# A change to a kernel

A Trainium2 kernel in Tile. Each change is traced through the code before it is run; then its result is given, and at the end why.

## The inputs

From the reference program:

~~~python
D_MODEL = 1024
BATCH = 1
SEQ = 512
DEPTH = 1
CTX_LEN = 256
GRID_W = 64
CHUNK = 64
EPS = 1e-6
GLA_HEADS = 4
GLA_DK = 64
GLA_DV = 128
GLA_INNER = GLA_HEADS * GLA_DV
GLA_RANK = 16
GLA_GATE_NORM = 16.0
SSD_HEADS = 8
SSD_P = 64
SSD_N = 64
SSD_GROUPS = 2
SSD_INNER = SSD_HEADS * SSD_P
SSD_CONV_DIM = SSD_INNER + 2 * SSD_GROUPS * SSD_N
CONV_K = 3
D_MIX = GLA_INNER + SSD_INNER
D_FF = -(-8 * D_MODEL // (3 * 256)) * 256
PROJ_SIZES = (GLA_HEADS * GLA_DK, GLA_HEADS * GLA_DK, GLA_INNER, GLA_INNER, 2 * GLA_RANK,
              SSD_INNER, SSD_CONV_DIM, 2 * SSD_HEADS)
D_IN_PROJ = sum(PROJ_SIZES)
PROJ_SPLITS = tuple(int(s) for s in np.cumsum(PROJ_SIZES)[:-1])
DEPTH_2 = 2
N_BRANCH = 4
BRANCH_WIDTH = 256
HEAD_DIM = 64
N_HEADS = BRANCH_WIDTH // HEAD_DIM
MLA_Q_RANK = 256
MLA_KV_RANK = 128
MLA_NOPE_DIM = 64
MLA_ROPE_DIM = 32
MLA_V_DIM = BRANCH_WIDTH // N_HEADS
ROPE_BASE = 10000.0
CONV_CH = BRANCH_WIDTH
CONV_WIDTH = 31
FORGET_BIAS_INIT = 3.0
TOP_K = 2
def setup_inputs(seed=0):
    out = dict(first_inputs(seed))
    for name, value in second_inputs(seed + 1).items():
        if name != "x":
            out[name + "_2"] = value
    return out
def setup_inputs(seed=0):
    import zlib
    import numpy as np
    out = dict(_drawn_inputs(seed))
    spreads = {}
    factors = {'conv_b': 4.02,
     'gla_bg_f': 2.769,
     'gla_bg_b': 2.969,
     'b_gate_2': 8.0,
     'b_forget_2': 56.232,
     'mla_q_norm_2': 8.0,
     'mla_kv_norm_2': 8.0,
     'conv_b_2': 6.546,
     'conv_ln_g_2': 7.291,
     'conv_ln_b_2': 8.0,
     'b_router_group_2': 4.623,
     'b_router_expert_2': 6.121}
    for name, (base, spread) in spreads.items():
        noise = np.random.default_rng([zlib.crc32(name.encode()), seed]).standard_normal(out[name].shape)
        drawn = base * np.exp(spread * noise) if base else spread * noise
        out[name] = jnp.asarray(drawn.astype(out[name].dtype))
    for name, factor in factors.items():
        out[name] = (out[name] * factor).astype(out[name].dtype)
    return out
~~~

## The kernel

This version passes the check below. Parts that the changes do not touch are left out, as marked.

~~~python
from contextlib import ExitStack, nullcontext, nullcontext
import numpy as np
import concourse.bass as bass
import concourse.tile as tile
from concourse import mybir
F32 = mybir.dt.float32
F32R = mybir.dt.float32r
BF = mybir.dt.bfloat16
I32 = mybir.dt.int32
AF = mybir.ActivationFunctionType
OP = mybir.AluOpType
AX = mybir.AxisListType.X
PSUM = bass.MemoryType.PSUM
DRAM = bass.MemoryType.DRAM
D = 1024
T = 512
# ... lines 17 to 24 left out
class Cols:
    def __init__(self):
        self.at = {}
        self.parts = []
        self.n = 0
    def add(self, name, a):
        a = np.ascontiguousarray(a)
        self.at[name] = self.n
        self.parts.append(a)
        self.n += a.shape[-1]
def per_part(v):
    return np.asarray(v).reshape(-1, 128).T
# ... lines 37 to 41 left out
def pack(i):
# ... lines 43 to 46 left out
    a["cT"] = np.ascontiguousarray(np.stack([per_part(i["c"][0]), per_part(i["c_ctx"])], axis=2))
# ... lines 48 to 50 left out
    q, k, v, r, lr, z, xbc, dt = np.split(wi, np.cumsum([256, 256, 512, 512, 32, 512, 768])[:7], axis=2)
    lrdt = np.concatenate([lr, dt], axis=2)
# ... lines 53 to 55 left out
    wg = np.zeros((32, 512), np.float32)
    wg[0:16, 0:256] = i["gla_wg_f"][0]
    wg[16:32, 256:512] = i["gla_wg_b"][0]
    a["wg"] = wg
# ... lines 60 to 62 left out
    a["wff"] = flat([np.concatenate([wgt[:, :, 128 * f:128 * f + 128], wup[:, :, 128 * f:128 * f + 128]], axis=2)
                     for f in range(NFT)])
    wd = kpack(i["w_down"][0])
    a["wdn"] = flat([wd[:, 11 * s + k0:11 * s + k1, 512 * h:512 * h + 512]
                     for s in range(2) for h in range(2) for k0, k1 in ((0, 4), (4, 8), (8, 11))])
    C0, C1, C2 = consts()
    V = C1
    V.add("bmod", per_part(i["b_mod"][0]))
    V.add("nmix", per_part(i["norm_mix_pre"][0]))
    V.add("nffn", per_part(i["norm_ffn_pre"][0]))
    cw = i["conv_w"][0].reshape(9, 768)
    V.add("convw", np.concatenate([per_part(cw[t]) for t in range(9)], axis=1))
    V.add("convb", per_part(i["conv_b"][0]))
    V.add("bgf", per_part(i["gla_bg_f"][0]))
    V.add("bgb", per_part(i["gla_bg_b"][0]))
    V.add("gnorm", per_part(i["gla_norm"][0]))
    V.add("snorm", per_part(i["ssd_norm"][0]))
    V = C2
    for l in range(2):
        g = lambda n: i[n + "_2"][l]
        w = kpack(g("w_in"))
        cq, ckv, kr, sb, cv, fx, ff, gt = np.split(w, np.cumsum([256, 128, 32, 768, 512, 768, 4])[:7], axis=2)
        swp = lambda m: np.concatenate([m[..., 16:], m[..., :16]], axis=-1)
        units = [cq]
        units += [np.concatenate([cv[:, :, 128 * f:128 * f + 128], cv[:, :, 256 + 128 * f:384 + 128 * f]], axis=2) for f in range(2)]
        units += [np.concatenate([ckv, kr, swp(kr), ff], axis=2)]
        units += [x[:, :, 256 * n:256 * n + 256] for x in (sb, fx) for n in range(3)]
        a[f"win{l}"] = flat(units)
        a[f"wgt{l}"] = flat([gt[:, :, 1024 * n + 256 * d:1024 * n + 256 * d + 256] for n in ORDER for d in range(4)])
# ... lines 92 to 95 left out
        a[f"mla{l}"] = np.ascontiguousarray(np.concatenate(
            [np.concatenate([un, ur.reshape(128, 2, 128), swp(ur).reshape(128, 2, 128)], axis=2).reshape(128, 1024),
             uk[..., :64].reshape(128, 256), uk[..., 64:].reshape(128, 256)], axis=1)).reshape(-1)
# ... lines 99 to 102 left out
        a[f"wr{l}"] = np.ascontiguousarray(np.concatenate([kpack(g("w_router_group")), kpack(g("w_router_expert"))], axis=2))
        ge = np.concatenate([g("w_exp_gate").reshape(32, 8, 128, 256), g("w_exp_up").reshape(32, 8, 128, 256)], axis=3)
        a[f"weg{l}"] = np.ascontiguousarray(ge.transpose(0, 2, 1, 3)).reshape(32, 128, 4096)
        de = g("w_exp_down").reshape(32, 2, 128, 1024)
        a[f"wed{l}"] = np.ascontiguousarray(de.reshape(32, 2, 128, 2, 512).transpose(0, 2, 3, 1, 4)).reshape(32, 128, 2048)
        V.add(f"bgate{l}", per_part(g("b_gate")))
        V.add(f"cw{l}", np.concatenate([per_part(g("conv_w")[t]) for t in range(31)], axis=1))
        V.add(f"cb{l}", per_part(g("conv_b")))
        V.add(f"cg{l}", per_part(g("conv_ln_g")))
        V.add(f"cbb{l}", per_part(g("conv_ln_b")))
        V.add(f"cn{l}", per_part(np.concatenate([g("mla_q_norm"), g("mla_kv_norm")])))
        bf = np.zeros((128, 1), np.float32)
        bf[64:68, 0] = g("b_forget")
        V.add(f"bf{l}", bf)
    a["pos"] = i["positions_2"].reshape(T)
    for n, c in enumerate((C0, C1, C2)):
        a[f"cst{n}"] = np.ascontiguousarray(np.concatenate(c.parts, axis=1))
    R = Cols()
    R.add("alog", np.concatenate([i["a_log_f"][0], i["a_log_b"][0]]))
    R.add("dtb", np.concatenate([i["dt_bias_f"][0], i["dt_bias_b"][0]]))
    R.add("dskip", i["d_skip"][0])
    R.add("nmixp", i["norm_mix_post"][0])
    R.add("nffnp", i["norm_ffn_post"][0])
    R.add("bmod", i["b_mod"][0])
    for l in range(2):
        for n in ("ln1_g", "ln1_b", "ln2_g", "ln2_b"):
            R.add(f"{n}{l}", i[n + "_2"][l])
        R.add(f"br{l}", np.concatenate([i["b_router_group_2"][l], i["b_router_expert_2"][l]]))
    a["rows"] = np.concatenate(R.parts)
    return a, (C0, C1, C2), R
def consts():
# ... lines 134 to 137 left out
    C0.add("ident", (r == c).astype(f))
    C0.add("ones", np.ones((128, 128), f))
# ... lines 140 to 149 left out
    C1.add("selb", np.repeat(s[:, :1], 128, axis=1))
    C1.add("hm", np.stack([(p < 64), (p >= 64)], axis=1).astype(f))
# ... lines 152 to 160 left out
class K:
    def __init__(self, tc, aps, out, C, R, dbg=None):
# ... lines 163 to 168 left out
        self.wsp = self.es.enter_context(tc.tile_pool(name="wsp", bufs=6))
# ... lines 170 to 174 left out
    def dump(self, name, ap):
        if self.dbg is not None and name in self.dbg:
            self.nc.gpsimd.dma_start(self.dbg[name], ap)
    def flat_ap(self, name, off, p, n):
        t = self.i[name]
        return bass.AP(tensor=t.tensor, offset=t.offset + off, ap=[[n, p], [1, n]])
    def load(self, name, off, n):
        R = self.wraw.tile([128, 2048], F32, name="R")
        self.last = self.nc.sync.dma_start(R[:, :n], self.flat_ap(name, off, 128, n))
        return R
    def row(self, name, off, n, p=128):
        t = self.i["rows"]
        return bass.AP(tensor=t.tensor, offset=t.offset + self.R.at[name] + off, ap=[[0, p], [1, n]])
    def consts(self, n, pool):
        t = pool.tile([128, self.C[n].n], F32, name=f"ct{n}")
        self.nc.gpsimd.dma_start(t, self.i[f"cst{n}"])
        for name, a in self.C[n].at.items():
            self.ct[name] = t, a
    def vec(self, name, c=0, n=1):
        t, a = self.ct[name]
        return t[:, a + c:a + c + n]
    def con(self, name, n=128):
        return self.vec(name, 0, n)
    def split(self, ap, n, lo=None):
        nc = self.nc
        H = self.wsp.tile([128, 512], F32R, name="H")
        L = self.wsp.tile([128, 512], F32R, name="L")
        nc.scalar.copy(H[:, :n], ap)
        (lo or nc.vector).tensor_sub(L[:, :n], ap, H[:, :n])
        return H, L
    def mm3(self, out, aH, aL, bH, bL, first, last):
        mm = self.nc.tensor.matmul
        mm(out, aH, bH, start=first, stop=False)
        mm(out, aH, bL, start=False, stop=False)
        mm(out, aL, bH, start=False, stop=last)
    def held(self, R, kt, w, WH, WL, lo=None):
# ... lines 211 to 213 left out
        for k0 in range(0, kt, hk):
            s = slice(k0, min(kt, k0 + hk))
            nc.scalar.copy(WH[:, s], v[:, s])
            (lo or nc.vector).tensor_sub(WL[:, s], v[:, s], WH[:, s])
        return [(WH[:, k], WL[:, k]) for k in range(kt)]
    def halves(self, R, kt, w, lo=None):
        v = R[:, :kt * w].rearrange("p (k w) -> p k w", w=w)
        hk = 512 // w
        res = []
        for k0 in range(0, kt, hk):
            k1 = min(kt, k0 + hk)
            H, L = self.split(R[:, k0 * w:k1 * w], (k1 - k0) * w, lo and lo[k0 // hk])
            Hv, Lv = (t[:, :(k1 - k0) * w].rearrange("p (k w) -> p k w", w=w) for t in (H, L))
            res += [(Hv[:, k - k0], Lv[:, k - k0]) for k in range(k0, k1)]
        return res
    def o1(self, R, kt, w, cts, toks, alloc, evac, lo=None):
        self.o1_s(self.halves(R, kt, w, lo), kt, cts, toks, alloc, evac)
    def o1_s(self, ks, kt, cts, toks, alloc, evac):
        for ci, (c0, m) in enumerate(cts):
            ps = alloc(ci)
            for k in range(kt):
                H, L = ks[k]
                for (xH, xL), t0, n, o in toks[ci] if isinstance(toks, dict) else toks:
                    self.mm3(ps[:m, o:o + n], H[:, c0:c0 + m], L[:, c0:c0 + m],
                             xH[:, k, t0:t0 + n], xL[:, k, t0:t0 + n], k == 0, k == kt - 1)
            evac(ci, ps)
    def o2a(self, R, kt, w, tts, alloc, evac, lo=None):
        self.o2a_s(self.halves(R, kt, w, lo), kt, tts, alloc, evac, 0, w)
    def o2a_s(self, ks, kt, tts, alloc, evac, c0, n):
        for (xH, xL), t, to in tts:
            ps = alloc(to)
            s = slice(t * 128, t * 128 + 128)
            for k in range(kt):
                H, L = ks[k]
                self.mm3(ps[:, :n], xH[:, k, s], xL[:, k, s], H[:, c0:c0 + n], L[:, c0:c0 + n], k == 0, k == kt - 1)
            evac(to, ps)
    def o2b(self, name, off, kts, xH, xL, kbase, alloc, evac):
# ... lines 251 to 253 left out
        for n in kts:
            R = self.load(name, off, n * 512)
            off += 128 * n * 512
            for H, L in self.halves(R, n, 512):
                for tt in range(4):
                    s = slice(tt * 128, tt * 128 + 128)
                    self.mm3(ps[tt], xH[:, kbase + k, s], xL[:, kbase + k, s], H, L, k == 0, k == nk - 1)
# ... lines 261 to 266 left out
        for k, (H, L) in enumerate(ks, k0):
# ... lines 268 to 283 left out
class Mod:
    def __init__(self, k, bank):
        self.k, self.bank = k, bank
    def unit(self, u):
# ... lines 288 to 291 left out
        for kt in range(8):
            g = kt % 4
            nc.tensor.matmul(p[32 * g:32 * g + 32, :256], k.SC[:, kt, :], Rv[:, kt, :], start=kt < 4, stop=kt >= 4)
        row = k.wsp.tile([128, 512], F32, name="row", tag="H")[:, :256]
        nc.scalar.copy(row, p[:, :256])
        return row
    def cols(self, us, between=None):
        k, nc = self.k, self.k.nc
        rows = []
# ... lines 301 to 305 left out
        for n, row in enumerate(rows):
# ... lines 307 to 318 left out
    def rowvec(self, u0, post, M, n0):
        k, nc = self.k, self.k.nc
        for n in (n0,):
# ... lines 322 to 325 left out
            row = self.unit(u)
# ... lines 327 to 331 left out
def block1_start(k):
    tc, nc = k.tc, k.nc
    V, A, G = nc.vector, nc.scalar, nc.gpsimd
    i = k.i
    xtp = k.xtp
    hH, hL = k.pair()
    cH = xtp.tile([128, 8, TC], F32R, name="cH")
    cL = xtp.tile([128, 8, TC], F32R, name="cL")
    with ExitStack() as es:
        P = lambda name, bufs, **kw: es.enter_context(tc.tile_pool(name=name, bufs=bufs, reuse_waits="tile", **kw))
# ... lines 342 to 370 left out
        for kt in range(8):
            p = pp.tile([128, TA], F32, name="bk2", bufs=3)
            for t in range(6):
                nc.tensor.transpose(p[:, t * 128:t * 128 + 128], xin[t][:, kt * 128:kt * 128 + 128], k.con("ident"))
# ... lines 375 to 385 left out
def block1_mixer(k, hl, hc):
    tc, nc = k.tc, k.nc
    V, A, G = nc.vector, nc.scalar, nc.gpsimd
    mm = nc.tensor.matmul
    i = k.i
    ident = k.con("ident")
    with ExitStack() as es:
        P = lambda name, bufs, **kw: es.enter_context(tc.tile_pool(name=name, bufs=bufs, reuse_waits="tile", **kw))
# ... lines 394 to 425 left out
        with ExitStack() as e2:
# ... lines 427 to 433 left out
            wg = ep.tile([32, 512], F32, name="wg")
# ... lines 435 to 568 left out
            rt = k.xtp.tile([128, 4, 512], F32, name="rt", tag="cH")
# ... lines 570 to 587 left out
        et = one.tile([128, 2, 2, 6], F32, name="et")
# ... lines 589 to 597 left out
        for ft in range(2):
# ... lines 599 to 601 left out
            for d in range(2):
# ... lines 603 to 633 left out
                c0, c1 = (4, 5) if d == 0 else (5, 4)
# ... lines 635 to 639 left out
            for hh in range(2):
                s = slice(64 * hh, 64 * hh + 64)
                pd = [rb(), rb()]
# ... lines 643 to 691 left out
        k.xr = k.es.enter_context(tc.tile_pool(name="xrp", bufs=1, side="right", reuse_waits="tile")).tile([128, 4, D], F32, name="xr")
# ... lines 693 to 771 left out
            py = ps.tile([128, 512], F32, name="py", bufs=2)
# ... lines 773 to 793 left out
        for kt in range(8):
            p = rb()
            src = rt if kt < 4 else zt
            c0 = 128 * (kt % 4)
# ... lines 798 to 803 left out
def block1_tail(k, oH, oL):
    tc, nc = k.tc, k.nc
    V, A, G = nc.vector, nc.scalar, nc.gpsimd
    i = k.i
    xr = k.xr
    with ExitStack() as es:
        es.enter_context(k.mpool)
        P = lambda name, bufs, **kw: es.enter_context(tc.tile_pool(name=name, bufs=bufs, reuse_waits="tile", **kw))
# ... lines 812 to 814 left out
        ident = k.con("ident")
# ... lines 816 to 818 left out
        def evac(half, first=True, last=True):
            def f(t, p):
                o = y[:, t, 512 * half:512 * half + 512]
                if first:
                    A.copy(o, p)
                else:
                    V.tensor_tensor(o, o, p, op=OP.add)
                if last:
                    A.activation(junk, o, AF.Square, accum_out=sq[:, t, half:half + 1])
# ... lines 828 to 835 left out
        def residual(t, M):
            rs = sums(t, sq[:, t, 1:2], sq[:, t, 0:1], 1e-6)
            V.scalar_tensor_tensor(y[:, t], y[:, t], rs, M, op0=OP.mult, op1=OP.mult)
            V.tensor_add(xr[:, t], xr[:, t], y[:, t])
# ... lines 840 to 842 left out
        ks = []
        for n in range(2):
            R = k.load("wout", off, 2048)
            off += 128 * 2048
            with tc.issue_after(k.mark.ins):
                ks += k.held(R, 4, 512, uH[:, 4 * n:4 * n + 4], uL[:, 4 * n:4 * n + 4], G)
# ... lines 849 to 851 left out
        def turn(g):
            for kt in range(8):
# ... lines 854 to 856 left out
                for j in range(2):
                    nc.tensor.transpose(o[:, 128 * j:128 * j + 128], y[:, 2 * g + j, 128 * kt:128 * kt + 128], ident)
# ... lines 859 to 863 left out
        for t in range(4):
            k.mul_res(ps4[t], oH, oL, t, ks, 0, 8)
            evac(1)(t, ps4[t])
            residual(t, k.M2)
            for h in range(2):
                A.activation(junk, xr[:, t, 512 * h:512 * h + 512], AF.Square, accum_out=sx[:, t, h:h + 1])
            A.activation(y[:, t], xr[:, t], AF.Copy, scale=sums(t, sx[:, t, 1:2], sx[:, t, 0:1], 1e-6))
        k.dump("x1", xr)
        first = [k.load("wff", f * 128 * 2048, 2048) for f in range(2)]
        w0 = [k.xtp.tile([128, 8, 256], F32R, name=n) for n in ("cH", "cL")]
        first = [k.held(first[0], 8, 256, *w0), k.halves(first[1], 8, 256)]
        fps = [[bank(), bank()] for f in range(2)]
        for g in range(2):
            turn(g)
            s = slice(256 * g, 256 * g + 256)
            for f in range(2):
                for ci in range(2):
                    for kt in range(8):
                        H, L = first[f][kt]
                        c = slice(128 * ci, 128 * ci + 128)
                        k.mm3(fps[f][ci][:, s], H[:, c], L[:, c], fH[:, kt, s], fL[:, kt, s], kt == 0, kt == 7)
        off = 0
        for s in range(2):
            for f in range(11):
                got = {}
                def ev(ci, p, f=f, got=got):
# ... lines 890 to 893 left out
                    else:
                        h = two.tile([128, T], F32, name="hh")
                        V.tensor_tensor(h, got["g"], p, op=OP.mult)
                        A.copy(uH[:, f], h)
# ... lines 898 to 907 left out
        ks = []
        for m in (4, 4, 3):
            R = k.load("wdn", off, m * 512)
            off += 128 * m * 512
            ks.append(k.held(R, 4, 512, *w0) if len(ks) == 1 else k.halves(R, m, 512))
        ps4 = [bank() for t in range(4)]
        for kk in range(4):
            for t in range(4):
                k.mul_res(ps4[t], uH, uL, t, ks[0][kk:kk + 1], kk, 11)
        for t in range(4):
            k.mul_res(ps4[t], uH, uL, t, ks[1] + ks[2], 4, 11)
            evac(1, False)(t, ps4[t])
            residual(t, k.M5)
        k.dump("xb1", xr)
class LN:
# ... lines 923 to 929 left out
    def half(self, t, h):
# ... lines 931 to 933 left out
        k.nc.vector.bn_stats(self.st[t][:, h], k.xr[:, t, 512 * h:512 * h + 512])
    def finish(self, t):
        k, nc = self.k, self.k.nc
        V, A, G = nc.vector, nc.scalar, nc.gpsimd
        small = lambda name, n=1: k.small.tile([128, n], F32, name=name, bufs=4)
        v, w, r, n = small("lnv"), small("lnw"), small("lnr"), small("lnn")
        st = self.st.pop(t)
        if self.junk is None:
            mv = small("bmv", 2)
            V.bn_aggr(mv, st)
            V.tensor_scalar(v, mv[:, 1:2], 1e-5, None, op0=OP.add)
            V.tensor_scalar(w, v, -0.5, None, op0=OP.mult)
            V.tensor_scalar(n, mv[:, 0:1], -1.0, None, op0=OP.mult)
        else:
            V.tensor_scalar(n, st[:, 0:1], st[:, 1:2], -1.0 / D, op0=OP.add, op1=OP.mult)
            for h in range(2):
                A.activation(self.junk, k.xr[:, t, 512 * h:512 * h + 512], AF.Square, bias=n, accum_out=st[:, 2 + h:3 + h])
            V.tensor_scalar(st[:, 2:3], st[:, 2:3], D * 1e-5, None, op0=OP.add)
            V.tensor_scalar(v, st[:, 3:4], st[:, 2:3], 1.0 / D, op0=OP.add, op1=OP.mult)
            V.tensor_scalar(w, st[:, 3:4], st[:, 2:3], -0.5 / D, op0=OP.add, op1=OP.mult)
        k.rsqrt1(r, v, w)
        V.tensor_mul(n, n, r)
        for h in range(2):
            x = k.xr[:, t, 512 * h:512 * h + 512]
            A.activation(x, x, AF.Identity, bias=n, scale=r)
            E = G if h and t < self.np else V
            E.tensor_mul(x, x, self.g[h])
            E.tensor_add(x, x, self.b[h])
def rope_tables(k):
    nc = k.nc
    V, A, G = nc.vector, nc.scalar, nc.gpsimd
    cos, sin = k.cos, k.sin
    w = k.big([4, 512])
    zero, pi, a, n = w[:, 0], w[:, 1].bitcast(I32), w[:, 2], w[:, 3]
    G.memset(zero, 0.0)
    for yd in k.yd:
        for j in range(2):
            G.dma_start(yd[T * j:T * j + T].rearrange("(p a) (b d) -> p (a b) d", p=128, d=512),
                        zero[:, None, :].to_broadcast([128, 8, 512]))
    t = k.i["pos"]
    G.dma_start(pi, bass.AP(tensor=t.tensor, offset=t.offset, ap=[[0, 128], [1, T]]))
    V.tensor_copy(a, pi)
    V.tensor_scalar(a, a, k.con("invf", 1), None, op0=OP.mult)
    V.tensor_scalar(n, a, float(1.0 / (2 * np.pi)), 12582912.0, op0=OP.mult, op1=OP.add)
    V.tensor_scalar(n, n, 12582912.0, None, op0=OP.subtract)
# ... lines 979 to 987 left out
    V.tensor_scalar(sin, sin, k.con("sgn", 1), None, op0=OP.mult)
    V.tensor_scalar(a, a, float(np.pi / 2), None, op0=OP.add)
    V.tensor_scalar(n, a, float(np.pi), None, op0=OP.is_gt)
# ... lines 991 to 993 left out
    V.tensor_copy(k.strib, k.con("stri"))
    V.tensor_copy(k.oneb, k.con("ones"))
def transposed_split(k, bank, xH, xL, t):
    nc = k.nc
    for h in range(2):
        p = bank()
        for c in range(4):
            nc.tensor.transpose(p[:, 128 * c:128 * c + 128], k.xr[:, t, 512 * h + 128 * c:512 * h + 128 * c + 128],
                                k.con("ident"))
        pv = p.rearrange("p (c t) -> p c t", c=4)
        o = slice(4 * h, 4 * h + 4), slice(128 * t, 128 * t + 128)
        nc.scalar.copy(xH[:, o[0], o[1]], pv)
        nc.vector.tensor_sub(xL[:, o[0], o[1]], pv, xH[:, o[0], o[1]])
def layer_mix(k, l):
    tc, nc = k.tc, k.nc
    V, A, G = nc.vector, nc.scalar, nc.gpsimd
    mm = nc.tensor.matmul
    i, xr = k.i, k.xr
    ident = k.con("ident")
    with ExitStack() as es:
        P = lambda name, bufs, **kw: es.enter_context(tc.tile_pool(name=name, bufs=bufs, reuse_waits="tile", **kw))
# ... lines 1015 to 1018 left out
        abank = lambda *_: pa.tile([128, 512], F32, name="sc", bufs=2)
        tbank = lambda *_: pa.tile([128, 512], F32, name="pt")
        obank = lambda *_: pa.tile([128, 512], F32, name="ov")
# ... lines 1022 to 1024 left out
        s1 = P("s1", 1)
# ... lines 1026 to 1038 left out
        fx = s1.tile([128, T], F32, name="fx")
        krf = s1.tile([128, T], F32, name="krf")
        css = s1.tile([128, 4, 2], F32, name="css")
        crs = s1.tile([128, 4, 2], F32, name="crs")
# ... lines 1043 to 1048 left out
        def cqev(c, n):
            def f(t, p):
                A.copy(ctk[t][:, 256 * c:256 * c + n], p[:, :n])
                A.activation(junk[:, :n], ctk[t][:, 256 * c:256 * c + n], AF.Square, accum_out=css[:, t, c:c + 1])
            return f
        ks = k.halves(nxt(256), 8, 256, (G, G, G, G))
        for t in range(4):
            transposed_split(k, bank, xH, xL, t)
            if t:
                k.o2a_s(ks, 8, tts[t - 1:t], bank, cqev(0, 256), 0, 256)
        k.o2a_s(ks, 8, tts[3:], bank, cqev(0, 256), 0, 256)
        hb = s1.tile([128, 32], F32, name="hb")
        V.tensor_scalar(hb, k.vec(f"bgate{l}", 0, 32), 0.5, None, op0=OP.mult)
        cw = s1.tile([128, 62], F32, name="cw")
        V.tensor_scalar(cw, k.vec(f"cw{l}", 0, 62), 0.5, None, op0=OP.mult)
        idb = s1.tile([128, 128], BF, name="idb")
        V.tensor_copy(idb, ident)
        mcb = s1.tile([128, 128], BF, name="mcb")
        V.tensor_copy(mcb, k.con("mnb"))
        msb = s1.tile([128, 128], BF, name="msb")
        V.tensor_copy(msb, k.con("strict"))
# ... lines 1070 to 1083 left out
        def conv(n):
            while taps and n:
# ... lines 1086 to 1088 left out
                if t == 0:
                    V.tensor_scalar(acc[:, f], src, w, k.vec(f"cb{l}", f), op0=OP.mult, op1=OP.add)
# ... lines 1091 to 1093 left out
        ks = k.halves(R, 8, 196)
        k.o2a_s(ks, 8, tts, bank, cqev(1, 128), 0, 128)
        k.o1_s(ks, 8, [(128, 68)], lat, bank, lambda ci, p: A.copy(krf[:68], p[:68]))
# ... lines 1097 to 1102 left out
        for c in range(3):
            p = tbank()
# ... lines 1105 to 1125 left out
        A.activation(fa[fr], krf[fr], AF.Abs, bias=bfc)
        A.activation(fa[fr], fa[fr], AF.Exp, scale=-1.0)
        A.activation(fa[fr], fa[fr], AF.Ln, bias=1.0)
        V.tensor_scalar(fm[fr], krf[fr], bfc, 0.0, op0=OP.add, op1=OP.min)
        V.tensor_sub(fa[fr], fa[fr], fm[fr])
        G.memset(one[fr], 1.0)
        V.tensor_tensor_scan(fx[fr], one[fr], fa[fr], 0.0, op0=OP.mult, op1=OP.add)
# ... lines 1133 to 1135 left out
        qt, kt = k.big([4, 512]), k.big([4, 512])
# ... lines 1137 to 1158 left out
        uk = k.halves(R[:, 1024:1536], 1, 512)
        conv(8)
        ckv = (cH[:, 2:3], cL[:, 2:3])
        k.o1_s(uk, 1, [(64 * h, 64) for h in range(4)], [(ckv, 0, T, 0)], bank,
               lambda ci, p: A.copy(kh[ci // 2][0:64, ci % 2], p[0:64]))
        k.o2a_s(uk, 1, [(ckv, t, t) for t in range(4)], bank, lambda t, p: A.copy(mv[:, t], p[:, :256]), 256, 256)
# ... lines 1165 to 1167 left out
        et = lambda: pB.tile([128, 512], F32, name="e", bufs=2)
        ut = lambda: pB.tile([128, 512], F32, name="u", bufs=2)
        ptt = lambda: pB.tile([128, 512], F32, name="ptt", bufs=3)
        tgt = lambda: pB.tile([128, 512], F32, name="tg", bufs=8)
        pm = pbank()
        for f in range(2):
            mm(pm, k.con("ones"), acc[:, f], start=f == 0, stop=f == 1)
# ... lines 1175 to 1178 left out
        for t in range(4):
            for f in range(2):
                mm(pv[:, t:t + 1], sq[:, f, 128 * t:128 * t + 128], k.con("ones", 1), start=f == 0, stop=f == 1)
        cv = s1.tile([128, 4], F32, name="cvv")
        cr = s1.tile([128, 4], F32, name="cvr")
# ... lines 1184 to 1186 left out
        for t in range(4):
            mm(pr[:, 128 * t:128 * t + 128], cr[:, t:t + 1].to_broadcast([128, 128]), ident, start=True, stop=True)
        ysH, ysL = yst()
        for f in range(2):
            V.tensor_tensor(acc[:, f], acc[:, f], pr, op=OP.mult)
            V.tensor_scalar(acc[:, f], acc[:, f], k.vec(f"cg{l}", f), k.vec(f"cbb{l}", f), op0=OP.mult, op1=OP.add)
# ... lines 1193 to 1210 left out
        def branch(n, tg, yH, yL, alloc=pbank):
            b = ORDER.index(n)
            def pev(c0):
                def f(ci, p):
                    o, t = (mb if c0 else ma)[:, ci], tg[c0 + ci]
# ... lines 1216 to 1224 left out
        def attend(kind, q, kk, v, scale, yH, yL, osc):
            for pr_ in range(2):
                for qt in range(4):
# ... lines 1228 to 1232 left out
                    for h in range(2):
                        p = abank()
                        if kind == "mla":
                            mm(p[:, :N], q[pr_][0:96, h, qs], kk[pr_][0:96, h, 0:N], start=True, stop=False)
                        else:
                            r = slice(64 * h, 64 * h + 64)
                            mm(p[:, :N], q[r, pr_, qs], kk[r, pr_, 0:N], start=True, stop=False)
                        if kind == "fox":
                            hd = 2 * pr_ + h
                            r0 = 64 * h
                            mm(p[:, :N], ident[r0:r0 + 4, r0 + hd:r0 + hd + 1].to_broadcast([4, 128]), fx[r0:r0 + 4, 0:N],
                               start=False, stop=False)
                        mm(p[:, qs], idb, msb if kind == "sb" else mcb, start=False, stop=True)
                        e = et()
# ... lines 1247 to 1254 left out
                        else:
                            V.reduce_max(mx[:, h:h + 1], p[:, :N], axis=AX)
# ... lines 1257 to 1260 left out
                        tp = tbank()
                        for b in range(qt + 1):
                            nc.tensor.transpose(tp[:, 128 * b:128 * b + 128], e[:, 128 * b:128 * b + 128], ident)
                        pt = ptt()
                        (A.copy if h else V.tensor_copy)(pt[:, :N], tp[:, :N])
                        pts.append(pt)
                    o = obank()
                    for h in range(2):
                        hd = 2 * pr_ + h
                        for b in range(qt + 1):
                            mm(o[64 * h:64 * h + 64, 0:128], v[:, b, 64 * hd:64 * hd + 64], pts[h][:, 128 * b:128 * b + 128],
# ... lines 1272 to 1284 left out
        attend("fox", *fxq, 1.0, dH, dL, 1.0)
        k.dump(f"yd{l}", dH.bitcast(F32))
        branch(1, gates(1), bH, bL)
        branch(3, gates(3), dH, dL, abank)
        mH, mL = k.pair()
        for kt in range(8):
            m = (mb if kt > 3 else ma)[:, kt % 4]
            A.copy(mH[:, kt], m)
            V.tensor_sub(mL[:, kt], m, mH[:, kt])
        lg, lb = [ut(), ut()], [tgt(), tgt()]
        for h in range(2):
            G.dma_start(lg[h], k.row(f"ln1_g{l}", 512 * h, 512))
            G.dma_start(lb[h], k.row(f"ln1_b{l}", 512 * h, 512))
        ln = LN(k, lg, lb, 2)
        def oev(c):
            def f(t, p):
                m = tgt()
                A.activation(m[:, :256], p[:, :256], AF.Copy, scale=0.5)
                s = xr[:, t, 256 * c:256 * c + 256]
                V.scalar_tensor_tensor(s, s, ALPHA, m[:, :256], op0=OP.mult, op1=OP.add)
                if c % 2:
                    ln.half(t, c // 2)
                if c == 3:
                    ln.finish(t)
            return f
        mt = [((mH, mL), t, t) for t in range(4)]
        ks = []
        for c in range(4):
            R = k.load(f"wo{l}", c * 128 * 2048, 2048)
            if c < 2:
                k.o2a(R, 8, 256, mt, bank, oev(c))
            elif c == 2:
                ks.append(k.held(R, 8, 256, k.big([8, 256], F32R), k.big([8, 256], F32R)))
            else:
                ks.append(k.halves(R, 8, 256))
        for t in range(4):
            for c in (2, 3):
                k.o2a_s(ks[c - 2], 8, mt[t:t + 1], bank, oev(c), 0, 256)
        k.dump(f"xm{l}", xr)
def layer_moe(k, l):
    tc, nc = k.tc, k.nc
    V, A, G = nc.vector, nc.scalar, nc.gpsimd
    mm = nc.tensor.matmul
    i, xr = k.i, k.xr
    ident = k.con("ident")
    xd, yd = k.xd[l], k.yd[l]
    units = 0
    def raw(src):
        nonlocal units
        n = units % 11
        units += 1
        R = k.big([2048]) if n < 8 else k.wraw.tile([128, 2048], F32, name="R")
        with tc.issue_after(k.last.ins) if units < 12 else nullcontext():
            nc.sync.dma_start(R, src)
        return R
    with ExitStack() as es:
        P = lambda name, bufs, **kw: es.enter_context(tc.tile_pool(name=name, bufs=bufs, reuse_waits="tile", **kw))
        s1 = P("m1", 1)
        pp = P("mps", 1, space=PSUM)
        gb = lambda: pp.tile([128, 512], F32, name="gb", bufs=2)
        db = lambda: pp.tile([128, 512], F32, name="db", bufs=2)
        xb = lambda: pp.tile([128, 512], F32, name="xb", bufs=3)
        hb = lambda: pp.tile([128, 512], F32, name="hb")
        XS = [k.xp.tile([128, 4, 2 * T], F32, name=f"XS{n}", tag=t) for n, t in enumerate(("xH", "xL"))]
        wr = k.wsp.tile([128, 512], F32, name="wr", tag="L")[:, :288].rearrange("p (k n) -> p k n", n=36)
        nc.scalar.dma_start(wr, i[f"wr{l}"])
        br = s1.tile([128, 36], F32, name="br")
        nc.scalar.dma_start(br, k.row(f"br{l}", 0, 36))
        L = k.wsp.tile([128, 512], F32, name="lg", tag="L")[:, :144].rearrange("p (t n) -> p t n", n=36)
        for t in range(4):
            nc.scalar.dma_start(xd[128 * t:128 * t + 128], xr[:, t])
            pl = gb()
            for h in range(2):
                p = xb()
                for c in range(4):
                    nc.tensor.transpose(p[:, 128 * c:128 * c + 128], xr[:, t, 512 * h + 128 * c:512 * h + 128 * c + 128], ident)
                xT = k.wsp.tile([128, 4, 128], F32, name="xT", tag="L" if h else "H")
                (A.copy if h else V.tensor_copy)(xT, p.rearrange("p (c t) -> p c t", c=4))
                for c in range(4):
                    kt = 4 * h + c
                    mm(pl[:, :36], xT[:, c], wr[:, kt], start=kt == 0, stop=kt == 7)
            V.tensor_add(L[:, t], pl[:, :36], br)
        rt = lambda shape, name: s1.tile([128] + shape, F32, name=name)
        k.dump(f"L{l}", L)
        it = k.con("iota", 256)
        def first(vals, n, oh, mx):
            V.reduce_max(mx, vals, axis=AX)
            V.tensor_tensor(oh, vals, mx[:, :, None].to_broadcast([128, 4, n]), op=OP.is_ge)
            V.scalar_tensor_tensor(oh, oh, -100.0, it[:, None, 0:n].to_broadcast([128, 4, n]), op0=OP.mult, op1=OP.add)
            mi = rt([4], "mi")
            V.tensor_reduce(mi, oh, axis=AX, op=OP.min)
            V.tensor_tensor(oh, oh, mi[:, :, None].to_broadcast([128, 4, n]), op=OP.is_equal)
        bc = lambda a, n: a[:, :, None].to_broadcast([128, 4, n])
        og, gm = rt([4, 4], "og"), rt([4], "gm")
        first(L[:, :, 0:4], 4, og, gm)
        gn = rt([4, 4], "gn")
        V.tensor_scalar(gn, og, -NEG, NEG, op0=OP.mult, op1=OP.add)
        tmp = k.wsp.tile([128, 4, 4, 32], F32, name="tmp", tag="L")
        se = tmp[:, 2]
        Mb = s1.tile([128, 4, 32], BF, name="Mb")
        V.tensor_tensor(se.rearrange("p t (g e) -> p t g e", e=8), L[:, :, 4:36].rearrange("p t (g e) -> p t g e", e=8),
                        gn[:, :, :, None].to_broadcast([128, 4, 4, 8]), op=OP.add)
        m1, m2 = rt([4], "m1"), rt([4], "m2")
        M = [rt([4, 32], "M0"), rt([4, 32], "M1")]
# ... lines 1389 to 1392 left out
        p = gb()
        mm(p[:, 0:128], k.strib, Mb.rearrange("p t e -> p (t e)"), start=True, stop=False)
        for t in range(3):
            mm(p[:, 32 * t + 32:128], k.oneb, Mb[:, t:t + 1].to_broadcast([128, 3 - t, 32]), start=False, stop=t == 2)
        for t in range(4):
            mm(p[:, 128:160], k.oneb, Mb[:, t], start=t == 0, stop=t == 3)
        cnt, st, sw = rt([32], "cnt"), rt([32], "st"), rt([32], "sw")
        wi = s1.tile([128, 32], I32, name="wi")
        V.tensor_copy(cnt, p[:, 128:160])
        V.tensor_tensor_scan(st, k.con("ones", 32), cnt, 0.0, op0=OP.mult, op1=OP.add)
        V.tensor_sub(st, st, cnt)
        rk, sj, wx = ([rt([4], f"{n}{j}") for j in range(2)] for n in ("rk", "sj", "wx"))
        pos = rt([2, 4], "pos")
        tm = [tmp[:, 0], tmp[:, 1]]
        stb = st[:, None, :].to_broadcast([128, 4, 32])
        pv = p[:, 0:128].rearrange("p (t e) -> p t e", e=32)
        for j in range(2):
# ... lines 1410 to 1412 left out
            V.reduce_sum(pos[:, j], tm[j], axis=AX)
        tid = rt([4], "tid")
        V.tensor_scalar(tid, it[:, 0:4], 128.0, k.con("pid", 1), op0=OP.mult, op1=OP.add)
        p8 = pos.rearrange("p j t -> p (j t)")
        ge, bl, sl = rt([8, 9], "ge"), rt([2, 4, 8], "bl"), rt([8], "sl")
        V.tensor_tensor(ge, p8[:, :, None].to_broadcast([128, 8, 9]), k.con("bnd", 9)[:, None, :].to_broadcast([128, 8, 9]), op=OP.is_ge)
        V.reduce_sum(sl, ge[:, :, 1:9], axis=AX)
# ... lines 1420 to 1424 left out
        for j in range(2):
            R = k.wsp.tile([128, 4, 128], F32, name="Rx", tag="H")
            for t in range(4):
                n = 4 * j + t
                V.tensor_scalar(R[:, t], it[:, 0:128], sl[:, n:n + 1], None, op0=OP.is_equal)
                mm(q[:, 0:8], R[:, t], bl[:, j, t], start=n == 0, stop=n == 7)
        xi = s1.tile([128, 8], I32, name="xi")
        V.tensor_copy(xi, q[:, 0:8])
        ep = P("ep", 2)
        for b in range(8):
            x = ep.tile([128, D], F32, name="xg", tag=("ey", "eH", "eL")[b % 3])
            G.indirect_dma_start(out=x, out_offset=None, in_=xd, in_offset=bass.IndirectOffsetOnAxis(ap=xi[:, b:b + 1], axis=0),
                                 bounds_check=T - 1, oob_is_err=False)
            for h in range(2):
                p = xb()
                for c in range(4):
                    kt = 4 * h + c
                    nc.tensor.transpose(p[:, 128 * c:128 * c + 128], x[:, 128 * kt:128 * kt + 128], ident)
                (A.copy if h else V.tensor_copy)(XS[h][:, :, 128 * b:128 * b + 128], p.rearrange("p (c t) -> p c t", c=4))
        for j in range(2):
            V.tensor_tensor(tm[j], stb, M[j], op=OP.mult)
            V.reduce_sum(sj[j], tm[j], axis=AX)
# ... lines 1447 to 1451 left out
        wsj = rt([4], "wsj")
        bad = rt([4], "bad")
# ... lines 1454 to 1460 left out
        V.tensor_scalar(tid, tid, 1.0, None, op0=OP.add)
        V.tensor_sub(m2, m2, m1)
        A.activation(m2, m2, AF.Exp)
        V.tensor_tensor(gn, L[:, :, 0:4], bc(gm, 4), op=OP.subtract)
        A.activation(gn, gn, AF.Exp)
        gp = rt([4], "gp")
        V.reduce_sum(gp, gn, axis=AX)
        V.tensor_scalar(m1, m2, 1.0, None, op0=OP.add)
        V.tensor_mul(m1, m1, gp)
        wk = rt([4], "wk")
        V.reciprocal(wk, m1)
        rhs = [rt([4, 2, 32], "rhs0"), rt([4, 2, 32], "rhs1")]
# ... lines 1473 to 1478 left out
        ix = s1.tile([128, 32], I32, name="ix")
        tk = [rt([32], "tk0"), rt([32], "tk1")]
        ws, z = rt([32], "ws"), rt([32], "z")
        def tables():
            places()
            q = hb()
            for n in range(8):
                j, t = n // 4, n % 4
                R = k.wsp.tile([128, 128], F32, name="Rt", tag="L")
                V.tensor_scalar(R, it[:, 0:128], wx[j][:, t:t + 1], None, op0=OP.is_equal)
                mm(q[:, :64], R, rhs[j][:, t].rearrange("p a e -> p (a e)"), start=n == 0, stop=n == 7)
# ... lines 1490 to 1492 left out
            V.tensor_copy(ix, tk[0])
# ... lines 1494 to 1498 left out
        mc = rt([4], "mc")
        V.reduce_max(mc[:, 0:1], cnt, axis=AX)
        for n in (1, 2, 3):
            V.tensor_scalar(mc[:, n:n + 1], mc[:, 0:1], 128.0 * n, None, op0=OP.is_gt)
        nx = s1.tile([128, 1], I32, name="nx")
        V.reduce_sum(mc[:, 0:1], mc[:, 1:4], axis=AX)
        V.tensor_copy(nx, mc[:, 0:1])
        def at(ap):
            E = mybir.EngineType
            v = nc.values_load(ap, engines=(E.Activation, E.DVE, E.Pool), min_val=0, max_val=2 * T - 128,
                               skip_runtime_bounds_check_because="bounded by the minimum taken above")
            return bass.ds(v, 128)
        def up(wg, w):
            eH = ep.tile([128, 8, 128], F32R, name="eH")
            eL = ep.tile([128, 8, 128], F32R, name="eL")
            for h in range(2):
                s = slice(4 * h, 4 * h + 4)
                A.copy(eH[:, s], XS[h][:, :, w])
                (G if h else V).tensor_sub(eL[:, s], XS[h][:, :, w], eH[:, s])
            pgu = gb()
            for u in range(2):
                for j, (H, L) in enumerate(k.halves(wg[u], 4, 512, (V, V, G, V) if u else (V, G, V, V))):
                    kt = 4 * u + j
                    k.mm3(pgu, eH[:, kt], eL[:, kt], H, L, kt == 0, kt == 7)
            s = ep.tile([128, 256], F32, name="es")
# ... lines 1524 to 1530 stand in the diff
            hH = ep.tile([128, 2, 128], F32R, name="hH")
            hL = ep.tile([128, 2, 128], F32R, name="hL")
# ... lines 1533 to 1540 stand in the diff
        def scatter(pd, e):
            y = ep.tile([128, D], F32, name="ey")
# ... lines 1543 to 1550 stand in the diff
                A.activation(y[:, 0, h], pd[h], AF.Copy, scale=w)
                V.scalar_tensor_tensor(y[:, 1, h], pd[h], w, y[:, 0, h], op0=OP.mult, op1=OP.subtract)
            ST = pool.tile([128, 512], F32R, name="ST", tag=tag)
            V.tensor_scalar(ST[:, 0:256], it, t0, None, op0=OP.is_equal)
            V.tensor_scalar(ST[:, 256:512], it, t1, None, op0=OP.is_equal)
            return ST, y
        def combine(kept, ln=None):
            for t in range(4):
                for h in range(2):
                    p = xb()
                    n = 2 * len(kept)
                    for a, (ST, y) in enumerate(kept):
                        for b in range(2):
                            mm(p, ST[:, 128 * t:128 * t + 128], y[:, b, h], start=a + b == 0, stop=2 * a + b == n - 1)
                    x = xr[:, t, 512 * h:512 * h + 512]
                    if ln is None:
                        V.tensor_add(x, x, p)
                    else:
                        V.scalar_tensor_tensor(x, x, 0.0, p, op0=OP.add, op1=OP.add, accum_out=ln.sums(t, h))
                if ln:
                    ln.finish(t)
                    if l == 1:
                        nc.sync.dma_start(k.out[128 * t:128 * t + 128], xr[:, t])
        weg, wed = i[f"weg{l}"], i[f"wed{l}"]
# ... lines 1575 to 1582 stand in the diff
                kept.append(keep(pd, ws[:, e:e + 1], tk[0][:, e:e + 1], tk[1][:, e:e + 1], ep, "ey"))
        def readback(t):
            ya = k.big([2, D])
            for j in range(2):
                nc.sync.dma_start(ya[:, j], yd[T * j + 128 * t:T * j + 128 * t + 128])
            return ya
        later = None
        W = load(0)
        for e in range(32):
            w, W = W, load(e + 1) if e < 31 else None
            if e == 30:
                lgb = k.big([2, D])
                nc.sync.dma_start(lgb[:, 0], k.row(f"ln2_g{l}", 0, D))
# ... lines 1596 to 1607 stand in the diff
                for j in range(2):
                    V.tensor_scalar(rk[j], rk[j], -128.0, None, op0=OP.add)
                    V.tensor_scalar(sj[j], sj[j], 128.0, None, op0=OP.add)
                V.tensor_scalar(st, st, 128.0, None, op0=OP.add)
                window()
                tables()
                with tc.For_i(0, 32, 1) as ev:
                    de = bass.ds(ev, 1)
                    c0 = s1.tile([128, 1], I32, name="c0")
                    cw = s1.tile([128, 3], F32, name="cw")
                    V.tensor_copy(c0, wi[:, de])
                    for n, a in enumerate((ws, tk[0], tk[1])):
# ... lines 1620 to 1631 stand in the diff
def body(tc, aps, out, C, R, dbg=None):
    k = K(tc, aps, out, C, R, dbg)
    nc = k.nc
    with k.es:
        dp = k.es.enter_context(tc.tile_pool(name="dp", bufs=1, space=DRAM))
        k.xd = [dp.tile([T, D], F32, name=f"xd{l}") for l in range(2)]
        k.yd = [dp.tile([2 * T, D], F32, name=f"yd{l}") for l in range(2)]
        if aps.get("x1") is None:
            with tc.tile_pool(name="xtp", bufs=1) as k.xtp, tc.tile_pool(name="c1", bufs=1) as k.c1p:
                k.consts(1, k.c1p)
                hl, hc = block1_start(k)
                oH, oL = block1_mixer(k, hl, hc)
                block1_tail(k, oH, oL)
        else:
            k.xr = k.es.enter_context(tc.tile_pool(name="xrp", bufs=1, side="right", reuse_waits="tile")).tile([128, 4, D], F32, name="xr")
            nc.sync.dma_start(k.xr, aps["x1"].rearrange("(t p) d -> p t d", p=128))
        k.c2 = k.es.enter_context(tc.tile_pool(name="c2", bufs=1, reuse_waits="tile"))
        k.consts(2, k.c2)
        k.cos, k.sin = (k.c2.tile([128, T], F32, name=n) for n in ("cos", "sin"))
        k.strib, k.oneb = (k.c2.tile([128, 128], BF, name=n) for n in ("strib", "oneb"))
# ... lines 1652 to 1670 left out
~~~

## The check

Each version is built for the chip and then run in the instruction-level simulator with its race detector on. The run must end, and the outputs must be finite and agree with the reference within bounds. A version can fail by a data race, a semaphore race, a deadlock, NaN or inf, wrong values, a read of memory that it has not written, or a refusal by the build. The simulator fills memory that was never written with NaN and refuses most reads of bytes that still belong to an earlier tile. Tile gives a tile its slot at its first write; tiles of one tag take their slots in the order in which the code first writes them, while other ready work may be reordered; a deadlock over slots is found when the kernel is built.

## Change 1, to the kernel above

~~~diff
--- before.py
+++ after.py
@@ -1524,7 +1524,7 @@
             A.activation(s, pgu[:, 0:256], AF.Silu)
             V.tensor_tensor(s, s, pgu[:, 256:512], op=OP.mult)
             return s
-        def down(h, wd):
+        def turned(h, wd):
             p = hb()
             for c in range(2):
                 nc.tensor.transpose(p[:, 128 * c:128 * c + 128], h[:, 128 * c:128 * c + 128], ident)
@@ -1533,8 +1533,10 @@
             pv = p[:, :256].rearrange("p (c t) -> p c t", c=2)
             A.copy(hH, pv)
             V.tensor_sub(hL, pv, hH)
+            return hH, hL, k.halves(wd, 4, 512, (V, G, V, V))
+        def down(hH, hL, ks):
             pd = [db(), db()]
-            for n, (H, L) in enumerate(k.halves(wd, 4, 512, (V, G, V, V))):
+            for n, (H, L) in enumerate(ks):
                 c = n % 2
                 k.mm3(pd[n // 2], hH[:, c], hL[:, c], H, L, c == 0, c == 1)
             return pd
@@ -1543,8 +1545,10 @@
             w = ws[:, e:e + 1]
             A.activation(y[:, :512], pd[0], AF.Copy, scale=w)
             V.tensor_scalar(y[:, 512:], pd[1], w, None, op0=OP.mult)
-            G.indirect_dma_start(out=yd, out_offset=bass.IndirectOffsetOnAxis(ap=ix[:, e:e + 1], axis=0), in_=y,
-                                 in_offset=None, bounds_check=2 * T - 1, oob_is_err=False)
+            n = G.indirect_dma_start(out=yd, out_offset=bass.IndirectOffsetOnAxis(ap=ix[:, e:e + 1], axis=0), in_=y,
+                                     in_offset=None, bounds_check=2 * T - 1, oob_is_err=False)
+            tc.declare_no_dep(n.ins, group=f"rows{l}", reason="distinct rows")
+            tc.add_to_no_dep_group(f"rows{l}", n.ins)
         def keep(pd, w, t0, t1, pool, tag):
             y = k.big([2, 2, 512], F32R)
             for h in range(2):
@@ -1575,8 +1579,8 @@
         kept = []
         def load(e):
             return [raw(weg[e][:, 2048 * u:2048 * u + 2048]) for u in range(2)] + [raw(wed[e])]
-        def finish(e, h, wd):
-            pd = down(h, wd)
+        def finish(e, *h):
+            pd = down(*h)
             if e not in KEEP:
                 scatter(pd, e)
             else:
@@ -1596,12 +1600,13 @@
                 nc.sync.dma_start(lgb[:, 1], k.row(f"ln2_b{l}", 0, D))
             h = up(w[:2], at(wi[0:1, e:e + 1]) if e else slice(0, 128))
             if later:
-                finish(*later)
+                finish(later[0], *turned(*later[1:]))
             later = e, h, w[2]
             if e == 30:
                 back = [readback(t) for t in range(4)]
             if 4 <= e < 8:
                 A.activation(xr[:, e - 4], xr[:, e - 4], AF.Copy, scale=ALPHA)
+        last = turned(*later[1:])
         rv = nc.values_load(nx[0:1, 0:1], min_val=0, max_val=3)
         with tc.If(rv > 0):
             with tc.For_i(0, rv, 1):
@@ -1620,12 +1625,12 @@
                         V.tensor_copy(cw[:, n:n + 1], a[:, de])
                     wg = [raw(weg[de, :, 2048 * u:2048 * u + 2048].rearrange("o p n -> (o p) n")) for u in range(2)]
                     wd = raw(wed[de].rearrange("o p n -> (o p) n"))
-                    pd = down(up(wg, at(c0[0:1, 0:1])), wd)
+                    pd = down(*turned(up(wg, at(c0[0:1, 0:1])), wd))
                     combine([keep(pd, cw[:, 0:1], cw[:, 1:2], cw[:, 2:3], k.wsp, "H")])
         for t in range(4):
             for j in range(2):
                 (G if j else V).tensor_add(xr[:, t], xr[:, t], back[t][:, j])
-        finish(*later)
+        finish(31, *last)
         ln = LN(k, [lgb[:, 0, :512], lgb[:, 0, 512:]], [lgb[:, 1, :512], lgb[:, 1, 512:]], 4, k.wsp.tile([128, 512], F32, name="ljunk", tag="H"))
         combine(kept, ln)
         k.dump(f"xo{l}", xr)
~~~

### Trace

1. The hunks, in order.
 - `down(h, wd)` splits. `turned` keeps `p = hb()`, the transposes, `hH`, `hL` (pool `ep`, 2 buffers) and returns `k.halves(wd, 4, 512, ...)` (wsp tags H and L, 6 buffers). `down(hH, hL, ks)` keeps the two `db()` banks and the matmuls.
 - `scatter` puts its indirect DMA into yd in a no-dependency group `rows{l}`.
 - `finish(e, *h)` passes its tail to `down`.
 - The expert loop calls `finish(later[0], *turned(*later[1:]))`.
 - `last = turned(*later[1:])` is new, ahead of `values_load` and the `If`.
 - The overflow loop calls `down(*turned(up(...), wd))`.
 - After the residual adds, `finish(31, *last)` replaces `finish(*later)`.

2. Argument shapes. `later = e, h, w[2]`, so `later[1:]` is `(h, wd)`, matching `turned(h, wd)`. It returns three values, `finish(e, *h)` collects three, and `down(hH, hL, ks)` takes three. In the overflow loop `up` returns the tile `s` and `wd` follows. `last` is a triple, and the literal 31 equals `later[0]` after trip e=31. Every name is bound before use.

3. Main loop by hand. Trip 0: `up` for expert 0, `later` is None. Trip 1: `up` for expert 1, then transposes, `hH`, `hL`, four splits, matmuls for expert 0. The old code called `db()` before the splits, but a slot is taken at first write, which is the matmul in both versions. Trips 15 and 31 run the same way, 31 finishing expert 30. The instruction stream inside the loop is unchanged apart from the scatter dependencies.

4. `halves(wd, 4, 512)`: hk = 512 // 512 = 1, so k0 = 0, 1, 2, 3 gives four H and four L tiles of 2 KiB per partition. `last` holds four of six slots in each tag from before the `If` until `finish(31, *last)`. Question: does the overflow body still fit?

5. Tag H in the overflow body, two slots free. In `up`, H0 and H1 are written and H2 needs H0 released. H0's last readers are the `mm3` calls for j=0, which need H0, L0, `eH`, `eL` and the bank `pgu`, none of which depends on H2. ScalarE can therefore wait on TensorE without a cycle. The second u repeats this. `turned` is the same: H2 waits for `mm3` of n=0, which needs `hH`, `hL` and `pd[0]`. Now that `halves` is called before `db()`, it could look as if H2 waits on something written later, but the two db banks are free: expert 30's pd was read before, and the previous trip's pd was read by `keep`. The `ST` tile of `keep(..., k.wsp, "H")` follows those matmuls and takes one released slot; `combine` then reads it.

6. Tag L, two free, or fewer. `tmp` is a wsp tile of tag L whose views `tm` may be used by `window()` or `places()`, whose bodies are partly left out. If it lives through the loop, the count is 6 - 4 - 1 = 1 free. One slot still streams: L1 waits for `mm3` j=0, which reads L0 only, then L2 waits for j=1. `V, G, V, V` puts L1 on GpSimd, and its earlier work there, `eL` for h=1, does not depend on L0. `tables` uses `Rt` one at a time, each read by one matmul. No visible body needs two L tiles of different k together. The hidden part of `window` could hold another, but no printed line shows it.

7. Other tags with `last` live. `hH` and `hL`: one of two buffers held, one free for the overflow trip, and its matmuls end within the trip. `hb` has one bank: `turned(31)` writes it, and `hH` and `hL` read it before the `If`; `tables` then writes it after that release. `db`: `last` holds none. The `es` tile and the raw `w[2]` of expert 31 used to live across the loop and now end before it, so `k.big` and `ep` are under less pressure. Space does not grow.

8. After the loop. `finish(31, *last)` reads H, L, `hH`, `hL` written before the `If`; the loop's tiles cannot take those slots because their readers come later. `keep` or `scatter` reads `ws` and `tk` after the loop, as the old call did, so those values are the same as before. `ljunk` needs one H slot, with two free even before the matmuls run. `combine(kept, ln)` sees the same list.

9. The scatters. Expert e writes rows `ix[:, e]` of yd. Each (token, choice) has one row of the 2T and belongs to one expert, so real rows are disjoint. Unused slots: the lines setting `tk[0]`, which is copied to `ix`, are left out; `bounds_check=2 * T - 1, oob_is_err=False` and `V.tensor_scalar(tid, tid, 1.0, ...)` suggest that an empty slot gets an index outside the range, so its write is dropped. An in-range padding write of zero would endanger real rows even under the old order. On GpSimd's DMA queue, the Trainium skill's DMA page states that completion is not ordered, so two scatters may now truly overlap; with distinct rows that harms nothing.

10. What else must scatters keep? The zeroing DMAs in `rope_tables` are not members of the group, so each scatter's dependency on them stays. The reuse of `y`: tag `ey` has two buffers, and its release depends on the scatter that reads it, so `y` for e+2 waits for scatter e. The group concerns dependencies between members; the y and `ix` edges go to non-members.

11. Readback at e=30. `finish(29)` has been issued by then, so the scatters precede the four `readback` calls, which are not in the group. Question: does the read wait on every scatter, or only the latest? Scatters up to 27 finish through the ey rotation if 29's `y` exists, leaving 28 beside 29. With the write-after-write edge gone, an edge from the read to each would settle it. The calls name the group explicitly, and a reader outside it should depend on all its writers; no printed line drops that edge. Whether the tracker keeps both is a residual risk, as is how the detector views dynamic rows.

12. Semaphores are generated, and Tile keeps several software DMA processors, so the added overlap does not by itself make two increments meet one hand-written wait. No new operand form appears: the F32R operands, GpSimd's SBUF-only subtractions and the PSUM reads by ScalarE and VectorE are as before.

13. Weighing. The riskiest access is the pair of unordered scatters followed by the readback, closed by disjoint rows and by the reader lying outside the group. Next are the four H and L slots held across the `If`, closed by the streaming in steps 5 and 6. Nothing certain to fail was found; the forecast is that the version passes, with a race on yd as the leading alternative and a slot deadlock after it.

Verdict before the run: it passes the check (chance of passing: 75 in 100).

### Result

The version deadlocked.

~~~text
DeadlockException: Deadlock detected!
Tile Rt_15393 (needed by I-15362, BassTileConditionalBlock from kernel.py::1611) is waiting for a slot of tag 'L' of pool 'wsp' (bufs=6); only 4 of that tag's slots are held (by L_15333, L_15337, L_15341, L_15345), but this control-flow block can't start until as many are free as its body uses.
If the tiles on a line above must be live at the same time, raise bufs= for their tag or give some of them another tag.
  line 1672, in kernel: with tile.TileContext(nc, schedule_with_timeline_sim=True) as tc:
~~~

## Trying a fix

The block at line 1611 is `with tc.If(rv > 0):`. It starts only when tag L of `wsp` (bufs=6) has as many free slots as its body uses; the message names `Rt_15393` as the tile lacking a slot. Four are held by L_15333, L_15337, L_15341 and L_15345, leaving two. They match the four low tiles of `last = turned(*later[1:])`, which the change put before the `If` and which `finish(31, *last)` reads only after it. The body writes eight `Rt`, eight low tiles in `up` and four in `turned`, so it rotates through all six. Streaming through two slots, as steps 5 and 6 argue, does not help, since the block is scheduled as one unit. Tag H has the same fault. A repair must hold no `wsp` tile across the block; splitting after it still precedes the residual adds.

~~~diff
--- before.py
+++ after.py
@@ -1607,5 +1607,4 @@
             if 4 <= e < 8:
                 A.activation(xr[:, e - 4], xr[:, e - 4], AF.Copy, scale=ALPHA)
-        last = turned(*later[1:])
         rv = nc.values_load(nx[0:1, 0:1], min_val=0, max_val=3)
         with tc.If(rv > 0):
@@ -1628,4 +1627,5 @@
                     pd = down(*turned(up(wg, at(c0[0:1, 0:1])), wd))
                     combine([keep(pd, cw[:, 0:1], cw[:, 1:2], cw[:, 2:3], k.wsp, "H")])
+        last = turned(*later[1:])
         for t in range(4):
             for j in range(2):
~~~

Across the `If` only expert 31's `es` tile and its raw `w[2]` stay live, exactly as in the passing kernel, so tags H and L are free to the body. After it, `last` takes four of six slots per tag and one `hb` bank; the residual adds need neither, and `ljunk` still fits. The remaining risk is the no-dependency group on yd, which the deadlock hid: a scatter or readback race could now show. Chance of passing: 85 in 100.

The patched version passed the check.

The run confirms that tag L no longer blocks the `If`; it was a simulator run, not a chip run. The patch cures the fault and gives up only the early transposes and splits of expert 31. "only expert 31's `es` tile and its raw `w[2]` stay live" is false: `back` and `lgb` do too. "must hold no `wsp` tile" is too wide: the message also names raising `bufs=` for the tag or giving some of the tiles another tag. "Tag H has the same fault" is inferred: the message names tag L alone, and the patch clears both tags at once.

## Why change 1 failed

The rule comes from the message: a control-flow block "can't start until as many are free as its body uses". Slots released only by readers that have to follow the block can never be freed for its entry. Before the change, `finish(*later)` stood after the block and both wrote and read its split tiles there, so no split tile of expert 31 was live across it.

On a chip. The build stops while the instructions are being ordered, so no program exists and nothing reaches a chip.

The trace in hindsight. Steps 5 and 6 went wrong. Step 4 had the right count and asked the right question, but step 6 answered "One slot still streams", treating the body of `tc.If` as ordinary code that takes slots one by one. It was assumed, not checked, that a conditional block may start with too few slots.

Step 13 repeats the error in "closed by the streaming in steps 5 and 6". Step 7 is different for `hH` and `hL`: the body writes one tile of each, and one of two slots is free, so that count fits the rule. Its remark that `ep` is under less pressure leaves out that `hH` and `hL` are now held across the block in place of `es`. Step 6 also allowed for `tmp` as a fifth holder, while the message lists four.

The race on `yd` raised in step 11 was not what stopped this version, whose build ended before any run. The patched version keeps the scatter group and the early readback, and passed the check with them.

To carry over. When a change moves first writes ahead of a runtime `If` or loop and leaves their readers behind it, subtract the slots held across the block from `bufs` and compare with the number of slots that the body uses of that tag. Reuse inside the body does not excuse a shortage at its entry.
